# A change to a kernel

A Trainium2 kernel in raw Bass. Each change is traced through the code before it is run; then its result is given, and at the end why.

## The inputs

From the reference program:

~~~python
D_MODEL = 1024
BATCH = 1
SEQ = 512
DEPTH = 2
HEAD_DIM = 64
N_HEADS = D_MODEL // HEAD_DIM
SB_HEADS = N_HEADS // 2
NSA_HEADS = N_HEADS - SB_HEADS
NSA_KV_GROUPS = 2
FOX_HEADS = N_HEADS
CMP_LEN = 32
CMP_STRIDE = 16
SEL_LEN = 64
SEL_TOP = 16
WINDOW = 512
N_BRANCH = 3
Q_BLOCK = 128
ROPE_THETA = 500000.0
ROT_DIM = HEAD_DIM // 4
D_FF = 256 * ((8 * D_MODEL // 3 + 255) // 256)
CONV_WIDTH = 3
NORM_EPS = 1e-6
N_EVEN = (DEPTH + 1) // 2
N_ODD = DEPTH // 2
SB_W = SB_HEADS * HEAD_DIM
NSA_QW = NSA_HEADS * HEAD_DIM
NSA_KVW = NSA_KV_GROUPS * HEAD_DIM
EVEN_SPLITS = (SB_W, SB_W, SB_W, NSA_QW) + (NSA_KVW,) * 6 + (NSA_HEADS * N_BRANCH,)
EVEN_IN = sum(EVEN_SPLITS)
FOX_W = FOX_HEADS * HEAD_DIM
ODD_SPLITS = (FOX_W, FOX_W, FOX_W, FOX_HEADS)
ODD_IN = sum(ODD_SPLITS)
N_ATT_HEADS = 8
ATT_W = N_ATT_HEADS * HEAD_DIM
N_IDX_HEADS = 4
IDX_DIM = HEAD_DIM
INDEX_TOPK_MAX = 256
D_SSM = D_MODEL
SSM_HEAD_DIM = 64
N_SSM_HEADS = D_SSM // SSM_HEAD_DIM
N_GROUPS = 2
def setup_inputs(seed=0):
    out = dict(first_inputs(seed))
    for name, value in second_inputs(seed + 1).items():
        if name != "x":
            out[name + "_2"] = value
    return out
def setup_inputs(seed=0):
    import zlib
    import numpy as np
    out = dict(_drawn_inputs(seed))
    spreads = {}
    factors = {'attn_norm': 3.016,
     'ev_cmp_pos_k': 8.0,
     'ffn_conv_b': 3.983,
     'final_norm': 2.742,
     'b_ada_2': 2.801,
     'norm_g_2': 3.016,
     'conv_b_2': 8.0,
     'd_skip_2': 3.855,
     'ssm_norm_g_2': 4.88}
    for name, (base, spread) in spreads.items():
        noise = np.random.default_rng([zlib.crc32(name.encode()), seed]).standard_normal(out[name].shape)
        drawn = base * np.exp(spread * noise) if base else spread * noise
        out[name] = jnp.asarray(drawn.astype(out[name].dtype))
    for name, factor in factors.items():
        out[name] = (out[name] * factor).astype(out[name].dtype)
    return out
~~~

## The kernel

This version passes the check below. Parts that the changes do not touch are left out, as marked.

~~~python
from collections import namedtuple
from contextlib import ExitStack
import numpy as np
import concourse.bass as bass
from concourse import mybir
F32 = mybir.dt.float32
F32R = mybir.dt.float32r
BF16 = mybir.dt.bfloat16
ALU = mybir.AluOpType
ACT = mybir.ActivationFunctionType
AX = mybir.AxisListType
P = 128
D = 1024
KD = D // P
SEQ = 512
NT = SEQ // P
# ... lines 17 to 21 left out
D_FF = 2816
FC = D_FF // P
FH = FC // 2
NCMP = 31
CMP_LEN = 32
CMP_STRIDE = 16
TOPK = 128
RAW = 5
PARTS = 3
ARENA = 23040
# ... lines 32 to 37 stand in the diff
POOLS = (0, 1, 2), (3, 4, 5), (6, 7)
LAYERS = 2
# ... lines 40 to 47 stand in the diff
        for k in range(KD):
            tiles.append((name, layer, k * P, cols))
    def proj(name, layer, start, width):
        for i in range(0, width, P):
            full(name, layer, list(range(start + i, start + min(i + P, width))))
    def tall(name, layer, kt, first=0):
# ... lines 54 to 68 stand in the diff
    start = {"ksw": (ksl, kwn), "vsw": (vsl, vwn)}
    start.update({name: [at + n * P for n in range(4)] for name, at in (("sk", sk), ("sq", sq), ("sv", sv))})
    compress = [(name, 0, l * DH, "twice") for name in ("ev_cmp_w_k", "ev_cmp_w_v") for l in range(CMP_LEN)]
    for i, (name, n) in enumerate(EVEN):
        if name == "nq":
# ... lines 74 to 78 left out
        tiles += compress[2 * i * KD:2 * (i + 1) * KD]
# ... lines 80 to 87 left out
    for layer in range(LAYERS):
# ... lines 89 to 108 left out
def vec_layout():
    at, n = {}, 0
    for name, layer, cols in (
        [("attn_norm", l, KD) for l in range(2)] + [("ffn_norm", l, KD) for l in range(2)]
        + [("conv_w", (l, j), FC) for l in range(2) for j in range(3)] + [("conv_b", l, FC) for l in range(2)]
        + [("final_norm", 0, KD), ("pos_k", 0, CMP_LEN), ("pos_v", 0, CMP_LEN), ("b_f", 0, 1), ("c", 0, KD)]
        + [("b_ada", l, 24) for l in range(2)] + [("norm_g", l, KD) for l in range(2)]
        + [("xconv_w", (l, j), 12) for l in range(2) for j in range(4)] + [("xconv_b", l, 12) for l in range(2)]
# ... lines 117 to 119 left out
        at[name, layer] = n
# ... lines 121 to 196 left out
def finish(steps):
    if isinstance(steps, STEPS_TYPE):
        for _ in steps:
            pass
def spread(*counts):
    return [i for _, i in sorted(((step + 0.5) / n, i) for i, n in enumerate(counts) for step in range(n))]
def alternate(order, *parts):
    def program(functions):
        def run(eng):
            steps = [f(eng) if f else (i for i in ()) for f in functions]
# ... lines 207 to 220 left out
def woven(order, *parts):
    def program(functions):
        def run(eng):
            steps = [f(eng) if f else (i for i in ()) for f in functions]
# ... lines 225 to 237 left out
class Signal:
    def __init__(self, sem, known, final=False):
        self.sem, self.known, self.count, self.at = sem, known or {}, 0, {}
        self.final = final
    def mark(self, key=None, n=1):
        self.count += n
        assert key is None or key not in self.at, key
        self.at[key] = self.count
        return self.sem, n
    def __getitem__(self, key):
        return self.sem, self.known.get(key, 1) if not self.final else self.known[key]
class Banks:
    def __init__(self, places, signals, known):
        self.places, self.signals, self.known = places, signals, known or {}
        self.at, self.drained, self.last, self.turn, self.panel_of = {}, {}, {}, {}, {}
        self.last_panel = self.known.get("panel_of")
    def take(self, pe, key, pool=ALL_BANKS):
# ... lines 255 to 257 left out
        if place in self.last:
            name, count = self.known["drained"][self.last[place]] if self.known else (next(iter(self.signals)), 1)
            pe.wait_ge(self.signals[name].sem, count)
        self.last[place] = key
        self.at[key] = place
        return self.places[place]
    def __getitem__(self, key):
        return self.places[self.known["at"][key] if self.known else 0]
    def drain(self, key, name):
        self.drained[key] = (name, self.signals[name].count)
SIGNALS = ["bank_filled", "act_made", "dve_made", "pool_made"]
def build(nc, ins, out, known=None, final=False):
    stream_of, x_in, vec_in, cf_in, cb_in, rot_in = ins
    tiles = stream()
# ... lines 272 to 278 stand in the diff
        def sb(name, shape, dt=F32):
            return ctx.enter_context(nc.sbuf_tensor(name, shape, dt))
        ring = sb("ring", [P, RAW, KD, P])
        wparts = sb("wparts", [P, PARTS, 2, KD, P], F32R)
        xT = sb("xT", [P, KD, SEQ])
        hT = sb("hT", [P, 2, KD, SEQ], F32R)
        hv = sb("hv", [P, 4, SEQ])
# ... lines 286 to 297 left out
        signals = {name: Signal(ctx.enter_context(nc.semaphore(name)), known and known["signals"][name], final)
                   for name in SIGNALS}
        filled, act_made, dve_made, pool_made = (signals[n] for n in SIGNALS)
        places = dict(enumerate(psum))
        places[NBANK] = last_bank
        banks = Banks(places, signals, known)
# ... lines 304 to 322 left out
        def col(name, layer, k=0, parts=P):
            o = VEC[name, layer] + k
            return vec[0:parts, o:o + 1]
        class Area:
# ... lines 327 to 338 left out
            def take_r(self, *shape):
                at = self.at
# ... lines 341 to 351 left out
        tile_no = [0]
        def mm(pe, *args, done=None, ends=None, **kw):
            i = pe.matmul(*args, **kw)
            if done is not None:
                i.then_inc(*filled.mark(done))
                if ends is not None:
                    filled.at["panel", ends] = filled.count
            elif ends is not None:
                i.then_inc(*filled.mark(("panel", ends)))
            return i
        def tp(pe, *args, done=None):
            i = pe.transpose(*args)
            if done is not None:
                i.then_inc(*filled.mark(done))
            return i
# ... lines 367 to 372 stand in the diff
            ends = panel if j == KD - 1 else None
            if kinds[panel] == "split":
                if j == 0:
                    pe.wait_ge(*(pool_made if panel in lo_on_pool else dve_made)["w_lo", panel])
                slot = place[panel] % PARTS
                return (wparts[:, slot, 0, j, :], wparts[:, slot, 1, j, :]), ends
            if j == 0:
                landed(pe, panel)
            return ring[:, panel % RAW, j, :], ends
        def pe_linear(pe, key, n, rhs, rows, ready):
            finish(pe_linear_steps(pe, key, n, rhs, rows, ready))
        def pe_linear_steps(pe, key, n, rhs, rows, ready, pool=ALL_BANKS):
            bank = banks.take(pe, (key, n), pool)
            for k in range(rows):
                (hi, lo), ends = tile_of(pe)
                if ready:
                    pe.wait_ge(*ready(k))
                last = k == rows - 1
                mm(pe, bank[:, :], lhsT=hi, rhs=rhs[:, 0, k, :], start=(k == 0), stop=False)
                mm(pe, bank[:, :], lhsT=hi, rhs=rhs[:, 1, k, :], start=False, stop=False)
                mm(pe, bank[:, :], lhsT=lo, rhs=rhs[:, 0, k, :], start=False, stop=last,
                   done=(key, n) if last else None, ends=ends)
                if k in (2, 5):
                    yield
            banks.panel_of[key, n] = (tile_no[0] - 1) // KD
        def pe_turn(pe, key, n, src, width=P, pool=ALL_BANKS, made=act_made):
# ... lines 399 to 403 left out
        def turned_bank(key, n, width=P):
            return banks[key, "nat", n][:, 0:NT * width].rearrange("p (t w) -> p t w", t=NT)
        split_at = {"act": 0, "dve": 0, "pool": 0}
        def keep_up(eng, who, key, ahead=PARTS - 1):
# ... lines 408 to 411 left out
            while split_at[who] <= min(upto, len(splits) - 1):
# ... lines 413 to 418 left out
                if who == "act":
                    landed(eng, p)
                    if i >= PARTS:
                        eng.wait_ge(*filled["panel", splits[i - PARTS]])
# ... lines 423 to 434 left out
        def dve_stack_lo(dve, dst, hi, src, side, halves, mark):
            dve.wait_ge(*act_made[(*mark, "hi", side)])
            for half in halves:
                dve.tensor_tensor(dst[HALF[half], :], src[HALF[side], :], hi[HALF[side], :].bitcast(F32), ALU.subtract)\
                   .then_inc(*dve_made.mark((*mark, "lo", half)))
# ... lines 440 to 447 left out
        def dve_lo(dve, hi, lo, src, key):
            dve.wait_ge(*act_made[key, "hi"])
            dve.tensor_tensor(lo, src, hi.bitcast(F32), ALU.subtract).then_inc(*dve_made.mark((key, "lo")))
        Norm = namedtuple("Norm", "key slot gain free", defaults=(None, None))
        mean_of = small[:, 240:242]
        roots = small[:, 232:240]
        def act_square(act, key, src, k, ring, waits, scale=1.0, depth=4):
# ... lines 455 to 460 left out
        def pool_sum(pool, key, dst, ring, k, depth=4):
# ... lines 462 to 481 left out
        def act_root(act, key, r):
            act.wait_ge(*dve_made[key, "inv"])
            act.activation(r, r, ACT.Sqrt).then_inc(*act_made.mark((key, "root")))
# ... lines 485 to 490 left out
        def pe_all_partitions(pe, key, diagonal, pool=ALL_BANKS):
# ... lines 492 to 494 left out
        def act_keep(act, key, dst):
            act.wait_ge(*filled[key, "rep"])
            act.activation(dst, banks[key, "rep"][:, :], ACT.Copy).then_inc(*act_made.mark((key, "rstd")))
            banks.drain((key, "rep"), "act_made")
# ... lines 499 to 512 left out
        def dve_h(dve, norm, k, src):
            dve.wait_ge(*act_made[(norm.key, k), "hi"])
            dve.scalar_tensor_tensor(out=hT[:, 1, k, :], in0=src, scalar=col(*norm.gain, k),
                                     in1=hT[:, 0, k, :].bitcast(F32), op0=ALU.mult, op1=ALU.subtract)\
               .then_inc(*dve_made.mark(((norm.key, k), "lo")))
        def shifted_norm(key, gain, shift, free, sums=None):
            def act_part(act):
# ... lines 520 to 522 left out
                for k in range(KD):
                    act.wait_ge(*dve_made[key, "scaled", k])
# ... lines 525 to 530 left out
            def dve_part(dve):
# ... lines 532 to 534 left out
                dve.wait_ge(*filled[key, "rep"])
                dve.wait_ge(*free)
                for k in range(KD + 1):
                    if k < KD:
                        if k >= 4:
                            dve.wait_ge(*dve_made[(key, k - 4), "lo"])
                        dve.scalar_tensor_tensor(out=hv[:, k % 4, :], in0=xT[:, k, :], scalar=gain(k),
                                                 in1=banks[key, "rep"][:, :], op0=ALU.mult, op1=ALU.mult)\
                           .then_inc(*dve_made.mark((key, "scaled", k)))
                        if k == KD - 1:
                            banks.drain((key, "rep"), "dve_made")
                    if k:
                        j = k - 1
                        dve.wait_ge(*act_made[(key, j), "hi"])
                        dve.scalar_tensor_tensor(out=hT[:, 1, j, :], in0=hv[:, j % 4, :], scalar=shift(j),
                                                 in1=hT[:, 0, j, :].bitcast(F32), op0=ALU.add, op1=ALU.subtract)\
                           .then_inc(*dve_made.mark(((key, j), "lo")))
# ... lines 552 to 554 left out
        def softmax_maps(key, maps, Pb, PT, mx, sm, ready, two=ALL_BANKS, out=ALL_BANKS, dve_every=2):
# ... lines 556 to 618 left out
            def dve_part(dve):
                for i in range(M + 3):
# ... lines 621 to 640 left out
                    if i >= 3:
# ... lines 642 to 644 left out
                        dve.wait_ge(*(pool_made[key, "gated", j] if m["gate"] is not None else dve_made[key, "inv", j]))
# ... lines 646 to 660 left out
                        pool.tensor_tensor(sm(j), sm(j), maps[j]["gate"], ALU.mult)\
# ... lines 662 to 664 left out
        def turned(key, src, dst, n, waits, free=()):
# ... lines 666 to 710 left out
        def project(items, ready, rtmp, vt, table=None, vt_free=None, pool=ALL_BANKS, norm=None, first=False, summed=False):
# ... lines 712 to 726 left out
                    linear = pe_linear_steps(pe, it["key"], it["n"], hT, KD, ready if i == 0 else None, pool)
# ... lines 728 to 752 left out
            def drained(eng, i):
# ... lines 754 to 768 left out
                if norm is None:
                    eng.activation(dst, src, ACT.Copy, scale=it.get("scale", 1.0)).then_inc(*made.mark(mark))
                else:
                    r = rstd[0:src.shape[0], norm.slot, :]
                    eng.scalar_tensor_tensor(out=dst, in0=src, scalar=it.get("scale", 1.0), in1=r, op0=ALU.mult,
                                             op1=ALU.mult).then_inc(*made.mark(mark))
# ... lines 775 to 807 left out
            def dve_part(dve):
                for i, it in enumerate(items):
# ... lines 810 to 819 left out
                    if it["kind"] != "own" and norm is not None:
# ... lines 821 to 826 left out
                    keep_up(pool, "pool", (it["key"], it["n"]))
                    yield
                    yield
                    yield
                yield
# ... lines 832 to 838 stand in the diff
            def act_part(act):
                if nxt and nxt.free is not None:
                    act.wait_ge(*nxt.free)
                for n in range(KD):
                    keep_up(act, "act", (key, n))
                    if nxt and nxt.gain is not None:
                        act.wait_ge(*dve_made[key, "x", n])
                        act_h(act, nxt, n, xT[:, n, :])
                    if nxt:
                        depth = 2 if also else 4
                        act_square(act, nxt.key, xT, n, hv, [dve_made[key, "x", n]], depth=depth)
                    if also:
                        act_square(act, also.key, xT, n, hv[:, 2:4, :], [], scale=col(*also.gain, n), depth=2)
            def dve_part(dve):
                for n in range(KD + 1):
                    if n < KD:
                        dve_bank(dve, (key, n))
                        bank, x = banks[key, n][:, :], xT[:, n, :]
                        if scale is not None:
                            if n >= 2:
                                dve.wait_ge(*dve_made[key, "x", n - 2])
                            dve.tensor_tensor(tmp[:, n % 2, :], bank, scale, ALU.mult)\
                               .then_inc(*dve_made.mark((key, "scaled", n)))
                            banks.drain((key, n), "dve_made")
                            dve.wait_ge(*dve_made[key, "scaled", n])
                            i = dve.tensor_tensor(x, x, tmp[:, n % 2, :], ALU.add)
                        elif gate is None:
                            i = dve.tensor_tensor(x, x, bank, ALU.add)
                        else:
                            i = dve.scalar_tensor_tensor(out=x, in0=bank, scalar=gate(n), in1=x, op0=ALU.mult,
                                                         op1=ALU.add)
# ... lines 870 to 875 stand in the diff
                for n in range(KD):
                    if nxt:
                        pool_sum(pool, nxt.key, rstd[:, nxt.slot, :], hv, n, 2 if also else 4)
                    if also:
                        pool_sum(pool, also.key, also.slot, hv[:, 2:4, :], n, 2)
            return act_part, pe_part, dve_part, pool_part
        def act_conv_start(act, key, n, cv, src, w, b):
            act.activation(cv, src, ACT.Identity, bias=b, scale=w).then_inc(*act_made.mark((key, "tap", n)))
# ... lines 884 to 892 left out
        def rope_parts(key, n, dst, table, width=SEQ, pool=ALL_BANKS, made=act_made):
# ... lines 894 to 899 left out
            def dve_part(dve, tmp):
# ... lines 901 to 906 left out
                dve.tensor_tensor(dst, dst, tmp, ALU.add).then_inc(*dve_made.mark((key, "roped", n)))
            return pe_part, dve_part
        prog = {"act": [], "pe": [], "dve": [], "pool": []}
        def then(parts=None, **kw):
            if parts is not None:
                for e, f in zip(("act", "pe", "dve", "pool"), parts):
                    prog[e].append(f)
            for e, f in kw.items():
                prog[e].append(f)
# ... lines 916 to 929 left out
        def pool_means(pool):
            pool.memset(mean_of[:, 0:1], 1.0 / D).then_inc(*pool_made.mark("mean_d"))
            pool.memset(mean_of[:, 1:2], 2.0 / D).then_inc(*pool_made.mark("means"))
        h0 = Norm("h0", 0, ("attn_norm", 0))
        def act_x(act):
            for t in range(NT):
                act.wait_ge(x_landed[t], 16)
                act.activation(squares[:, t, :], x_nat[:, t, :], ACT.Square, scale=D ** -0.5,
# ... lines 938 to 949 stand in the diff
                    keep_up(act, "act", ("kvc", 0), 1)
            for k in range(2, KD, 2):
                act.wait_ge(*dve_made[("h0", k), "lo"])
                act.activation(xT[:, k, :], banks["x", k][:, :], ACT.Copy).then_inc(*act_made.mark(("x", k)))
                banks.drain(("x", k), "act_made")
            act.wait_ge(cf_landed, 16)
        def dve_x(dve):
            dve.wait_ge(ident_landed, 16)
            dve.wait_ge(vec_landed, 16)
            for t in range(NT):
                dve.wait_ge(*act_made["h0", "mean", t])
            r = roots[:, 0:NT]
            dve.tensor_scalar(r, mean0, EPS, None, ALU.add).then_inc(*dve_made.mark(("h0", "eps")))
            dve.wait_ge(*dve_made["h0", "eps"])
            dve.reciprocal(r, r).then_inc(*dve_made.mark(("h0", "inv")))
# ... lines 965 to 971 stand in the diff
                banks.drain(("x", k), "dve_made")
            dve.wait_ge(cf_landed, 16)
        def pool_x(pool):
            pool.wait_ge(cf_landed, 16)
        then(act=act_x, pe=pe_x, dve=dve_x, pool=pool_means)
        then(pool=pool_x)
# ... lines 978 to 981 left out
        onat = A.take(NT, D)
# ... lines 983 to 1015 left out
        then(dve=dve_rot)
        then(project(items_kv, h_at("h0"), rtmp, vt, ROPE8, norm=h0, first=True, summed=True))
        def dve_kin(dve):
            for n, name in enumerate(("pos_k", "pos_v")):
# ... lines 1020 to 1022 left out
                for half in range(2):
                    ls = slice(half * CMP_STRIDE, (half + 1) * CMP_STRIDE)
                    first = half * CMP_STRIDE
# ... lines 1026 to 1032 left out
        then(dve=dve_kin, pool=pool_blocks)
        rope_c = rope_parts("kcr", 0, kcr[:, 0:NCMP], ("perm8", cst("cosc"), cst("sinc")), NCMP, (3,))
        def pe_compress(pe):
            for step in range(2 * CMP_LEN // KD):
                n, first = divmod(step * KD, CMP_LEN)
# ... lines 1038 to 1214 left out
        for b, qt, h in MAPS:
# ... lines 1216 to 1218 left out
            maps.append(dict(
# ... lines 1220 to 1225 left out
                gate=gates[:, qt, 3 * h + 1 + b:3 * h + 2 + b],
# ... lines 1227 to 1234 left out
        def pe_sb(pe):
            def scores(h, kt):
                side = h % 2
                pe.wait_ge(*act_made["sq", h, "hi", 1 - side])
                pe.wait_ge(*dve_made["sk", h, "lo", 1 - side])
                pe.wait_ge(*dve_made["sq", h, "lo", 1])
# ... lines 1241 to 1260 left out
            def values(h):
                for kt in range(NT):
                    pe.wait_ge(*act_made["a", h, kt])
                pe.wait_ge(*dve_made["sv", "turned", h // 2])
                bank = banks.take(pe, ("so", h), (NBANK,))
                for qt in range(NT):
                    for kt in range(qt + 1):
                        mm(pe, bank[:, qt * DH:(qt + 1) * DH], lhsT=aa[kt][:, (qt - kt) * P:(qt - kt + 1) * P],
                           rhs=sv[:, kt, h * DH:(h + 1) * DH], start=(kt == 0), stop=(kt == qt),
                           done=("so", h) if (qt, kt) == (NT - 1, NT - 1) else None)
# ... lines 1271 to 1279 left out
        def act_sb(act):
            def head(h, kt):
# ... lines 1282 to 1286 left out
                act.activation(za[kt], za[kt], ACT.Exp, scale=-1.0).then_inc(*act_made.mark(("z2", h, kt)))
# ... lines 1288 to 1358 left out
        then(alternate(order, project(items, None, rtmp, vt, ROPE8, pool=(4, 5, 6), norm=h0),
                       (act_compress, pe_compress, dve_compress), (act_sb, pe_sb, dve_sb, pool_sb),
                       stacks(EARLY_STACKS), (act_cmp, pe_cmp, dve_cmp), nsa, stacks(LATE_STACKS)))
        oT = Area().take_r(2, KD, SEQ)
        then(act=lambda act: keep_up(act, "act", ("mix0", 0)), dve=lambda dve: keep_up(dve, "dve", ("mix0", 0)))
# ... lines 1364 to 1368 left out
        then(act=lambda act: act.activation(csil, vec[:, VEC["c", 0]:VEC["c", 0] + KD], ACT.Silu)
             .then_inc(*act_made.mark("csil")))
        def ffn(layer, norm, nxt, arena_free):
            key = f"f{layer}"
            scale = rstd[:, norm.slot, :]
            A = Area()
            gT = A.take_r(2, FH, SEQ)
# ... lines 1376 to 1379 left out
            tmp = A.take(2, SEQ)
            also = Norm("xs", A.take(SEQ), ("final_norm", 0)) if layer else None
            def dve_ada(dve, step):
                l, b, k = step
                panel = ada_panel[step]
                landed(dve, panel)
                w = ring[:, panel % RAW, :, :].rearrange("p a b -> p (a b)")
                if k == 0:
                    dve.wait_ge(*act_made["csil"])
                    if b:
                        dve.wait_ge(*filled["mod", l, b - 1])
                    i = dve.tensor_scalar(acc, w, csil[:, 0:1], None, ALU.mult)
                else:
                    dve.wait_ge(*dve_made["ada", l, b, k - 1])
                    i = dve.scalar_tensor_tensor(out=acc, in0=w, scalar=csil[:, k:k + 1], in1=acc, op0=ALU.mult,
                                                 op1=ALU.add)
                i.then_inc(*dve_made.mark(("ada", l, b, k)))
                dve_made.at["ada panel", panel] = dve_made.count
            def pe_ada(pe, l, b):
                pe.wait_ge(*dve_made["ada", l, b, KD - 1])
                bank = banks.take(pe, ("mod", l, b))
                for i in range(KD):
                    mm(pe, bank[:, i:i + 1], lhsT=acc[:, i * P:(i + 1) * P], rhs=cst("ones")[:, 0:1], start=True,
                       stop=True, done=("mod", l, b) if i == KD - 1 else None)
            def dve_mod(dve, l, b):
                dve.wait_ge(*filled["mod", l, b])
                o = VEC["b_ada", l] + KD * b
                m = 24 * l + KD * b
                dve.tensor_tensor(mod[:, m:m + KD], banks["mod", l, b][:, 0:KD], vec[:, o:o + KD], ALU.add)\
                   .then_inc(*dve_made.mark(("mod", l, b)))
                banks.drain(("mod", l, b), "dve_made")
                if b == 1:
                    dve.wait_ge(*dve_made["mod", l, b])
                    o = VEC["norm_g", l]
                    dve.scalar_tensor_tensor(out=gsc[:, 8 * l:8 * l + 8], in0=mod[:, m:m + KD], scalar=1.0,
                                             in1=vec[:, o:o + 8], op0=ALU.add, op1=ALU.mult)\
                       .then_inc(*dve_made.mark(("gsc", l)))
                    dve.wait_ge(*dve_made["gsc", l])
                    if l == 0:
                        o = VEC["final_norm", 0]
                        dve.tensor_tensor(ggsc, gsc[:, 0:KD], vec[:, o:o + KD], ALU.mult)\
# ... lines 1421 to 1427 stand in the diff
                    for n in chunks:
                        steps = pe_linear_steps(pe, (key, "a"), n, hT, KD, h_at(key) if n == 0 else None)
                        next(steps), next(steps)
                        if n == 0:
                            pe_rms_sums(pe, norm)
                        finish(steps)
                        steps = pe_linear_steps(pe, (key, "b"), n, hT, KD, None)
                        next(steps)
# ... lines 1436 to 1443 stand in the diff
                    act.wait_ge(*dve_made[key, "g", n])
                    act_hi(act, gT[:, 0, n % FH, :], sl[:, n % 3, :], (key, "g", n))
                def act_part(act):
                    if first == 0:
                        act.wait_ge(*arena_free)
                    for n in chunks:
                        if n > first:
# ... lines 1451 to 1460 left out
                        if n >= 3:
                            act.wait_ge(*dve_made[(key, "g", n - 3), "lo"])
# ... lines 1463 to 1466 left out
                def dve_part(dve):
                    def lo(n):
# ... lines 1469 to 1471 left out
                    for n in chunks:
# ... lines 1473 to 1480 left out
                        if n > first:
                            lo(n - 1)
                        dve_conv_taps(dve, (key, "a"), n, cv[:, n % 3, :], an[:, n % 3, :],
                                      [col("conv_w", (layer, 1), n), col("conv_w", (layer, 0), n)])
# ... lines 1485 to 1487 left out
                           .then_inc(*dve_made.mark((key, "g", n)))
                        banks.drain(((key, "b"), n), "dve_made")
                        if n - 1 in complete:
                            dve_mod(dve, layer, complete[n - 1])
                        for step in ada_steps(layer, n):
# ... lines 1493 to 1503 stand in the diff
        h1 = Norm("h1", 0, ("attn_norm", 1), filled[("f0", "b"), FC - 1])
        ffn(0, f0, h1, filled["mix0", KD - 1])
        def act_rot(act):
            act.wait_ge(*dve_made["nq", "roped", 3])
            act.dma_start(rot[:, :, :].rearrange("p a b -> p (a b)"), rot_in[:, 2 * SEQ:4 * SEQ]).then_inc(rot_landed, 16)
        then(act=act_rot)
# ... lines 1510 to 1512 left out
        v1 = A.take(NT, D)
        onat1 = A.take(NT, D)
# ... lines 1515 to 1520 left out
        def act_f(act):
# ... lines 1522 to 1524 left out
            act.activation(lf[0:16, :], lf[0:16, :], ACT.Exp, scale=-1.0).then_inc(*act_made.mark("f2"))
# ... lines 1526 to 1536 left out
        def dve_cum(dve):
# ... lines 1538 to 1555 left out
            dve.tensor_copy(parts3[64:80, :], rest[0:16, :]).then_inc(*dve_made.mark("lo"))
# ... lines 1557 to 1564 left out
        def dve_q1(dve, c):
            for side in range(2):
                if c >= 2:
                    dve.wait_ge(*filled["fox", "s", 8 * (c - 2) + 4 * side + 3])
                at = stack_of(c, side)
# ... lines 1570 to 1574 left out
        def dve_k1(dve, c):
            for side in range(2):
                at = stack_of(c, side)
# ... lines 1578 to 1583 left out
        then(act=lambda act: act.wait_ge(*filled[("f0", "y"), KD - 1]), dve=lambda dve: dve.wait_ge(*filled[("f0", "y"), KD - 1]))
        then(project(items[:4], h_at("h1"), None, vt1, norm=h1, first=True))
        then(act=act_f, dve=dve_cum)
        maps = []
        for h in range(16):
            c, side = divmod(h, 2)
            at = stack_of(c, side)
# ... lines 1591 to 1614 left out
        def act_xn(act):
            act.wait_ge(*dve_made["r2"])
            act.activation(roots, roots, ACT.Sqrt).then_inc(*act_made.mark(("L0h", "root")))
# ... lines 1618 to 1635 left out
        def pool_y(pool, k):
            if k == 0:
                pool.wait_ge(*act_made["xn", "rstd"])
                pool.wait_ge(*dve_made[("L0h", KD - 1), "lo"])
# ... lines 1640 to 1643 left out
        then(pe=pe_xn, act=act_xn, dve=dve_xn)
        ROPE32 = ("perm32", rot[:, 0, :], rot[:, 1, :])
        def block2(l, nxt, hfree, arena_free):
# ... lines 1647 to 1657 left out
            xbc = A.take(12, SEQ)
# ... lines 1659 to 1675 left out
            def act_vdw(act):
                act.wait_ge(*filled[K + "vdw", 0])
                bank = banks[K + "vdw", 0]
                act.activation(vt_wi[0:4, :], bank[96:100, :], ACT.Copy, scale=0.5).then_inc(*act_made.mark((K + "wi", "T", 0)))
# ... lines 1680 to 1701 left out
            then(act=lambda act: act.wait_ge(*arena_free), dve=lambda dve: dve.wait_ge(*arena_free))
            if l == 0:
                then(dve=lambda dve: dve.wait_ge(rot_landed, 32))
            then(project(items, h_at(hk), rtmp, vt, ROPE32))
            then(act=act_swap)
            def conv(chunks, silu_now, pool=ALL_BANKS):
                def pe_conv(pe):
                    for n in chunks:
                        linear = pe_linear_steps(pe, K + "xbc", n, hT, KD, None, pool)
# ... lines 1711 to 1713 left out
                def silu(act, n):
                    act.wait_ge(*dve_made[K + "xbc", "taps", n, 2])
                    act.activation(xbc[:, n, :], xbc[:, n, :], ACT.Silu).then_inc(*act_made.mark((K + "xbc", "silu", n)))
# ... lines 1717 to 1729 left out
                def dve_conv(dve):
                    for n in chunks:
# ... lines 1732 to 1734 left out
                        dve_conv_taps(dve, K + "xbc", n, xbc[:, n, :], banks[K + "xbc", n][:, :],
                                      [xw(2, n), xw(1, n), xw(0, n)])
                        banks.drain((K + "xbc", n), "dve_made")
# ... lines 1738 to 1745 left out
            def late_silu(act):
                for n in CONVS[EARLY:]:
                    act.wait_ge(*dve_made[K + "xbc", "taps", n, 2])
                    act.activation(xbc[:, n, :], xbc[:, n, :], ACT.Silu).then_inc(*act_made.mark((K + "xbc", "silu", n)))
# ... lines 1750 to 1753 left out
            def act_dt(act):
# ... lines 1755 to 1758 left out
                act.activation(t, t, ACT.Exp, scale=-1.0).then_inc(*act_made.mark(K + "d2"))
# ... lines 1760 to 1821 left out
            def dve_top(dve):
                dve.wait_ge(*dve_made[K + "sc", NT - 1, 3])
                for qt in range(1, NT):
# ... lines 1825 to 1827 left out
                    for r in range(TOPK // 8):
                        if r:
                            dve.wait_ge(*dve_made[K + "rep", qt, r - 1])
# ... lines 1831 to 1850 left out
            for qt in range(NT):
                for h in range(8):
# ... lines 1853 to 1858 left out
                    maps.append(dict(qk=[(q[r, h // 2, qt * P:W], k_of[h % 2][:, 0:W])], width=W, masks=ms,
                                     v=lambda t: v[:, t, :], out=onat[:, qt, h * DH:(h + 1) * DH],
                                     gate=None, add=None))
# ... lines 1862 to 1988 left out
            def pool_queries(pool):
                for i, _ in enumerate(queries_pool(pool)):
                    n, step = divmod(i, 3)
# ... lines 1992 to 2003 left out
            first = 3 * len(later) + 2 + 3 * EARLY - index_steps
# ... lines 2005 to 2024 left out
            st = A.take(3, D)
# ... lines 2026 to 2032 left out
            def pe_ssd(pe):
                for n in range(KD):
                    pe.wait_ge(*act_made[K + "xbc", "silu", n])
# ... lines 2036 to 2065 left out
                for c in range(KD):
                    if c == 0:
# ... lines 2068 to 2071 left out
                        pe.wait_ge(*dve_made[K + "st", NT - 2, 1])
# ... lines 2073 to 2090 left out
            def act_ssd(act):
# ... lines 2092 to 2095 left out
                for h in range(16):
# ... lines 2097 to 2100 left out
                    elif h >= 2:
                        act.wait_ge(*filled[K + "st", NT - 2, 1])
# ... lines 2103 to 2114 left out
            def dve_ssd(dve):
# ... lines 2116 to 2123 left out
                for t in range(NT - 1):
                    if t < FIRST:
                        keep_up(dve, "dve", (K + "z", t))
                    for g in range(2):
                        d = xd[:, t, g * 512:(g + 1) * 512].rearrange("p (h c) -> p h c", h=8)
                        dve.wait_ge(*dve_made[K + "xd", t, g])
                        if t:
                            dve.wait_ge(*filled[K + "st", t - 1, g])
                        dve.tensor_tensor(xds[:, g, :].rearrange("p (h c) -> p h c", h=8), d, heads_of(None, t, g, 2),
                                          ALU.mult).then_inc(*dve_made.mark((K + "xds", t, g)))
                    for g in range(2):
                        dst = st[:, t, g * 512:(g + 1) * 512]
                        bank = banks[K + "st", t, g][:, :]
                        if t == 0:
                            dve.wait_ge(*filled[K + "st", t, g])
                            dve.tensor_copy(dst, bank).then_inc(*dve_made.mark((K + "st", t, g)))
                        else:
                            dve.wait_ge(*act_made[K + "cd"])
                            dve.wait_ge(*dve_made[K + "st", t - 1, g])
# ... lines 2143 to 2147 left out
                            dve.wait_ge(*filled[K + "st", t, g])
                            dve.tensor_tensor(dst, dst, bank, ALU.add).then_inc(*dve_made.mark((K + "st", t, g)))
                        banks.drain((K + "st", t, g), "dve_made")
# ... lines 2151 to 2186 left out
            ys_hi = Area(xbc_at).take_r(KD, SEQ)
            ys_lo = Area().take_r(KD, SEQ)
            oa = Area(xbc_at + KD * SEQ).take_r(4, SEQ), Area(oT_at).take_r(4, SEQ)
            gn = K + "gn"
# ... lines 2191 to 2199 left out
            def pool_gate(pool):
                for k in range(KD):
                    pool.wait_ge(*act_made[gn, "sq", k])
                    g, j = divmod(k, 4)
                    dst = rstd[:, g, :]
                    if j > 1:
                        pool.wait_ge(*pool_made[gn, "sum", k - 1])
                    if j:
                        pool.tensor_tensor(dst, sq2[:, k - 1, :] if j == 1 else dst, sq2[:, k, :], ALU.add)\
                            .then_inc(*pool_made.mark((gn, "sum", k)))
            def act_gate(act):
                act.wait_ge(*filled[K + "y", KD - 1])
                for i in range(KD):
# ... lines 2213 to 2224 left out
                    act.activation(sq2[:, i, :], xbc[:, i, :], ACT.Square).then_inc(*act_made.mark((K + "gn", "sq", i)))
# ... lines 2226 to 2235 left out
            then(pe=pe_gate, act=act_gate, dve=dve_gate, pool=pool_gate)
            AHEAD = {0: "ya", 4: "gla"}
            def root_of(g):
                return roots[:, NT * g:NT * g + NT]
            def act_gn(act):
                for k in range(KD):
                    if k in AHEAD:
                        keep_up(act, "act", (K + AHEAD[k], 0))
                    if k == 0:
                        act_root(act, (gn, 0), root_of(0))
                        act_root(act, (gn, 1), root_of(1))
# ... lines 2247 to 2269 stand in the diff
                    pe.wait_ge(*dve_made[(K + "oa", k), "lo"])
                oa_in, ys_in = Pair(*oa), Pair(ys_hi, ys_lo)
                for n in range(0, KD, 2):
                    for m in (n, n + 1):
                        pe_linear(pe, K + "ya", m, oa_in, 4, None)
                    if n == 0:
                        pe_spread(pe, 0)
# ... lines 2277 to 2285 stand in the diff
                    for m in (n, n + 1):
                        keep_up(act, "act", (K + "ya", m))
                    for m in (n, n + 1):
                        for j, key in enumerate(("gla", "gls")):
                            act_bank(act, (K + key, m))
                            if m >= 2:
                                act.wait_ge(*dve_made[(K + "mg", m - 2), "lo"])
# ... lines 2293 to 2295 left out
                        keep_up(act, "act", (K + "ys", m))
# ... lines 2297 to 2360 left out
        def dve_out(dve):
# ... lines 2362 to 2374 left out
            first = roots[:, NT:2 * NT]
            dve.wait_ge(*filled["first", "ms"])
            dve.tensor_scalar(first, banks["first", "ms"][:, 0:NT], EPS, None, ALU.add).then_inc(*dve_made.mark("first"))
            banks.drain(("first", "ms"), "dve_made")
            dve.wait_ge(*dve_made["first"])
            dve.wait_ge(*filled["fin", "ms"])
            dve.tensor_tensor(r_fin, first, banks["fin", "ms"][:, 0:NT], ALU.add).then_inc(*dve_made.mark(("fin", "eps")))
# ... lines 2382 to 2397 left out
        then(pe=pe_out, act=act_out, dve=dve_out, pool=pool_out)
# ... lines 2399 to 2401 left out
        def _(sp):
            for t in range(NT):
                sp.dma_start(x_nat[:, t, :], x_in[t * P:(t + 1) * P, :]).then_inc(x_landed[t], 16)
            for i in range(n_panels):
                if i >= RAW:
# ... lines 2407 to 2409 left out
                    sp.wait_ge(*(lo_made["w_lo", old] if kind == "split" else filled["panel", old] if kind == "PE"
# ... lines 2411 to 2424 left out
        def _(act):
# ... lines 2426 to 2430 left out
        def _(pe):
# ... lines 2432 to 2434 left out
        def _(dve):
# ... lines 2436 to 2438 left out
        def _(pool):
# ... lines 2440 to 2442 left out
    return {"signals": {n: dict(s.at) for n, s in signals.items()}, "at": dict(banks.at),
            "drained": dict(banks.drained), "panel_of": dict(banks.panel_of)}
def pack_stream(inputs):
    tiles = stream()
    assert len(tiles) % KD == 0
    a = np.zeros((len(tiles) // KD, P, KD, P), np.float32)
    for t, (name, layer, row, cols) in enumerate(tiles):
# ... lines 2450 to 2482 left out
    for name, src in (("pos_k", "ev_cmp_pos_k"), ("pos_v", "ev_cmp_pos_v")):
# ... lines 2484 to 2488 left out
def kernel(**inputs):
# ... lines 2490 to 2496 left out
    def program(known, final=False):
# ... lines 2498 to 2502 left out
    _, known = program(None)
    _, known = program(known)
    nc, _ = program(known, final=True)
    r = run(nc, [{n + "_dram": a for n, a in arrays.items()}], core_ids=[0])
    return np.asarray(r.results[0]["out_dram"]).reshape(1, SEQ, D)
~~~

## The check

Each version is built for the chip and then run in the instruction-level simulator with its race detector on. The run must end, and the outputs must be finite and agree with the reference within bounds. A version can fail by a data race, a semaphore race, a deadlock, NaN or inf, wrong values, a read of memory that it has not written, or a refusal by the build. The simulator fills memory that was never written with NaN and refuses most reads of bytes that still belong to an earlier tile. The race detector takes semaphore waits and drains, with what follows from them, as order. Queue order serves between TensorE's matmuls and transposes, except in the row-tile case below; on another engine it does not order a compute instruction's write after an earlier compute instruction's read, whatever the distance. It also counts as data races, when nothing orders them, two engines on one PSUM bank and 32-partition quadrant, reads included; two matmuls from different row tiles of one tiling mode into one bank and quadrant; and two Pool instructions in which different Q7 cores both read or both write the same 16 partitions, the cores being counted from each operand's start partition. A wait on an engine's compute instruction covers its earlier compute instructions. Most reads of SBUF or PSUM bytes last written under another tensor's name are refused, padding included.

## Change 1, to the kernel above

~~~diff
--- before.py
+++ after.py
@@ -32,6 +32,7 @@
 NBANK = 7
 CONVS = (8, 9, 10, 11, 0, 1, 2, 3, 4, 5, 6, 7)
 EARLY = 5
+ADA_BETWEEN = {1: 2, 3: 5, 5: 8}
 TAIL = 5
 DSA_EVERY = 4
 ALL_BANKS = tuple(range(NBANK))
@@ -40,8 +41,10 @@
 EVEN = [("sk", 0), ("sq", 0), ("sv", 0), ("sk", 1), ("sq", 1), ("nq", 0), ("nq", 1), ("sv", 1), ("sk", 2), ("sq", 2), ("nq", 2)]
 EVEN += [("sv", 2), ("nq", 3), ("sk", 3), ("sq", 3), ("gates", 0), ("sv", 3), ("ksw", 0), ("ksw", 1), ("vsw", 0), ("vsw", 1)]
 def ada_steps(layer, n):
-    first = 2 * n if n < 2 else n + 2
-    return [(layer, j // KD, j % KD) for j in range(first, first + (2 if n < 2 else 1))]
+    step = n if n < FH else n + len(ADA_BETWEEN)
+    return [(layer, step // KD, step % KD)] if step < 3 * KD else []
+def ada_between(layer):
+    return [(layer, (FH + i) // KD, (FH + i) % KD) for i in range(len(ADA_BETWEEN))]
 def stream():
     tiles = []
     def full(name, layer, cols):
@@ -54,15 +57,20 @@
         for n in range(KD):
             for k in range(first, first + kt):
                 tiles.append((name, layer, k * P, list(range(n * P, n * P + P))))
+    def modulation(steps):
+        return [("w_ada_2", l, k * P, list(range(b * D + i * P, b * D + i * P + P))) for l, b, k in steps for i in range(KD)]
     def ffn(layer):
         for n in range(FC):
             proj("ffn_w_in", layer, n * P, P)
             proj("ffn_w_in", layer, D_FF + n * P, P)
-            for l, b, k in ada_steps(layer, n):
-                for i in range(KD):
-                    tiles.append(("w_ada_2", l, k * P, list(range(b * D + i * P, b * D + i * P + P))))
+            tiles.extend(modulation(ada_steps(layer, n)))
             if n % FH == FH - 1:
+                at = len(tiles)
                 tall("ffn_w_out", layer, FH, n + 1 - FH)
+                if n == FH - 1:
+                    for panel, step in reversed(list(zip(ADA_BETWEEN.values(), ada_between(layer)))):
+                        after = at + (panel + 1) * KD
+                        tiles[after:after] = modulation([step])
     sq, sk, sv, nq, kc, vc, ksl, vsl, kwn, vwn, g = 0, 512, 1024, 1536, 2048, 2176, 2304, 2432, 2560, 2688, 2816
     proj("ev_w_in", 0, kc, P)
     proj("ev_w_in", 0, vc, P)
@@ -272,7 +280,8 @@
     kinds = ["PE" if t[0].startswith("ev_cmp") else "DVE" if t[0] == "w_ada_2" else "split" for t in tiles[::KD]]
     place = np.cumsum([k == "split" for k in kinds]) - 1
     splits = [p for p, k in enumerate(kinds) if k == "split"]
-    ada_panel = dict(zip([st for l in range(2) for n in range(FC) for st in ada_steps(l, n)],
+    ada_panel = dict(zip([st for l in range(2) for n in range(FC)
+                          for st in ada_steps(l, n) + (ada_between(l) if n == FH - 1 else [])],
                          [p for p, k in enumerate(kinds) if k == "DVE"]))
     n_tiles = stream_of.shape[0] * KD
     with ExitStack() as ctx:
@@ -367,6 +376,8 @@
         def landed(eng, panel):
             eng.wait_ge(panel_landed[panel % RAW], 16 * (panel // RAW + 1))
         def tile_of(pe):
+            while kinds[tile_no[0] // KD] == "DVE":
+                tile_no[0] += KD
             t = tile_no[0]
             tile_no[0] += 1
             panel, j = divmod(t, KD)
@@ -832,7 +843,7 @@
             return act_part, pe_part, dve_part, pool_part
         def item(key, n, kind, dst=None, **kw):
             return dict(key=key, n=n, kind=kind, dst=dst, **kw)
-        def back_to_x(key, src, rows, ready, nxt, gate=None, scale=None, tmp=None, also=None):
+        def back_to_x(key, src, rows, ready, nxt, gate=None, scale=None, tmp=None, also=None, do=None):
             def pe_part(pe):
                 for n in range(KD):
                     pe_linear(pe, key, n, src, rows, ready if n == 0 else None)
@@ -870,6 +881,8 @@
                         i.then_inc(*dve_made.mark((key, "x", n)))
                         if scale is None:
                             banks.drain((key, n), "dve_made")
+                        if do is not None:
+                            do(dve, n)
                     if n and nxt and nxt.gain is not None:
                         dve_h(dve, nxt, n - 1, xT[:, n - 1, :])
             def pool_part(pool):
@@ -938,12 +951,12 @@
                                accum_out=mean0[:, t:t + 1]).then_inc(*act_made.mark(("h0", "mean", t)))
             act.wait_ge(vec_landed, 16)
             keep_up(act, "act", ("kvc", 0), 0)
-            act_root(act, "h0", roots[:, 0:NT])
             for k in range(KD):
                 act.wait_ge(*filled["x", k])
                 act_h(act, h0, k, banks["x", k][:, :])
+                if k == 3:
+                    act_root(act, "h0", roots[:, 0:NT])
                 if k == 0:
-                    act.wait_ge(*dve_made[("h0", 0), "lo"])
                     act.activation(xT[:, 0, :], banks["x", 0][:, :], ACT.Copy).then_inc(*act_made.mark(("x", 0)))
                     banks.drain(("x", 0), "act_made")
                 if k == 5:
@@ -965,7 +978,7 @@
             keep_up(dve, "dve", ("kvc", 0), 0)
             for k in range(KD):
                 dve_h(dve, h0, k, banks["x", k][:, :])
-                if k == 3:
+                if k == 5:
                     dve_diagonal(dve, "h0", r, rstd[:, 0, :])
             for k in range(1, KD, 2):
                 dve.tensor_copy(xT[:, k, :], banks["x", k][:, :]).then_inc(*dve_made.mark(("x", k)))
@@ -1421,7 +1434,6 @@
                            .then_inc(*dve_made.mark("ggsc"))
                         dve.wait_ge(*dve_made["ggsc"])
             complete = {n: b for n in range(FC) for _, b, k in ada_steps(layer, n) if k == KD - 1}
-            final = max(complete)
             def parts(first):
                 chunks = range(first, first + FH)
                 def pe_part(pe):
@@ -1436,8 +1448,6 @@
                         if n == 0:
                             pe_rms_spread(pe, norm)
                         finish(steps)
-                        for _ in ada_steps(layer, n):
-                            tile_no[0] += KD
                         if n - 1 in complete:
                             pe_ada(pe, layer, complete[n - 1])
                 def act_g(act, n):
@@ -1493,11 +1503,12 @@
                             dve_ada(dve, step)
                     lo(chunks[-1])
                 return act_part, pe_part, dve_part
+            def dve_between(dve, n):
+                if n in ADA_BETWEEN:
+                    dve_ada(dve, ada_between(layer)[list(ADA_BETWEEN).index(n)])
             then(parts(0))
-            then(back_to_x((key, "y0"), gT, FH, lambda k: dve_made[(key, "g", k), "lo"], None, scale=scale, tmp=tmp))
+            then(back_to_x((key, "y0"), gT, FH, lambda k: dve_made[(key, "g", k), "lo"], None, scale=scale, tmp=tmp, do=dve_between))
             then(parts(FH))
-            if final == FC - 1:
-                then(pe=lambda pe: pe_ada(pe, layer, complete[final]), dve=lambda dve: dve_mod(dve, layer, complete[final]))
             then(back_to_x((key, "y"), gT, FH, lambda k: dve_made[(key, "g", FH + k), "lo"], nxt, scale=scale, tmp=tmp,
                            also=also))
             return also
@@ -2247,23 +2258,25 @@
                     act.wait_ge(*dve_made[gn, "scaled", k])
                     act_hi(act, ys_hi[:, k, :], hv[:, k % 4, :], (K + "ys in", k))
             def dve_gn(dve):
-                for k in range(KD):
+                for k in range(KD + 1):
                     if k in AHEAD:
                         keep_up(dve, "dve", (K + AHEAD[k], 0))
                     if k == 0:
                         for g in range(2):
                             dve_inverse(dve, (gn, g), root_of(g))
                             dve_diagonal(dve, (gn, g), root_of(g), rstd[:, g, :])
-                    g = k // 4
-                    dve.wait_ge(*filled[(gn, g), "rep"])
-                    if k >= 4:
-                        dve.wait_ge(*dve_made[(K + "ys in", k - 4), "lo"])
-                    dve.scalar_tensor_tensor(out=hv[:, k % 4, :], in0=xbc[:, k, :], scalar=col("ssm_g", l, k),
-                                             in1=banks[(gn, g), "rep"][:, :], op0=ALU.mult, op1=ALU.mult)\
-                       .then_inc(*dve_made.mark((gn, "scaled", k)))
-                    if k % 4 == 3:
-                        banks.drain(((gn, g), "rep"), "dve_made")
-                    dve_lo(dve, ys_hi[:, k, :], ys_lo[:, k, :], hv[:, k % 4, :], (K + "ys in", k))
+                    if k < KD:
+                        g = k // 4
+                        dve.wait_ge(*filled[(gn, g), "rep"])
+                        if k >= 4:
+                            dve.wait_ge(*dve_made[(K + "ys in", k - 4), "lo"])
+                        dve.scalar_tensor_tensor(out=hv[:, k % 4, :], in0=xbc[:, k, :], scalar=col("ssm_g", l, k),
+                                                 in1=banks[(gn, g), "rep"][:, :], op0=ALU.mult, op1=ALU.mult)\
+                           .then_inc(*dve_made.mark((gn, "scaled", k)))
+                        if k % 4 == 3:
+                            banks.drain(((gn, g), "rep"), "dve_made")
+                    if k:
+                        dve_lo(dve, ys_hi[:, k - 1, :], ys_lo[:, k - 1, :], hv[:, (k - 1) % 4, :], (K + "ys in", k - 1))
             then(act=act_gn, dve=dve_gn)
             def pe_merge(pe):
                 for k in range(4):
@@ -2277,9 +2290,11 @@
                         pe_group(pe, 1)
                     for m in (n, n + 1):
                         pe_linear(pe, K + "gla", m, hT, KD, None)
+                        steps = pe_linear_steps(pe, K + "gls", m, hT, KD, None)
+                        next(steps), next(steps)
                         if m == 0:
                             pe_spread(pe, 1)
-                        pe_linear(pe, K + "gls", m, hT, KD, None)
+                        finish(steps)
                         pe_linear(pe, K + "ys", m, ys_in, KD, lo_of(K + "ys in") if m == 0 else None)
             def act_merge(act):
                 for n in range(0, KD, 2):
~~~

### Trace

**Step 1. Inventory, in diff order.**
- `ADA_BETWEEN = {1: 2, 3: 5, 5: 8}` is new.
- `ada_steps` and `ada_between` redistribute the 24 modulation steps of each layer.
- `stream` inserts three `w_ada_2` panels inside the first `ffn_w_out` run.
- `ada_panel` enumerates the steps through a new expression.
- `tile_of` skips panels of kind "DVE", replacing a manual skip in the FFN `pe_part`.
- `back_to_x` gains `do`, called on the Vector queue. It touches `acc`, ring slots and `dve_made`.
- `act_x` moves `act_root` to k == 3 and removes the wait on `dve_made[("h0", 0), "lo"]`. It touches PSUM bank ("x", 0), `xT` and `roots`.
- `dve_x` moves `dve_diagonal` from k == 3 to k == 5.
- The `final` handling goes, and `y0` receives `dve_between`.
- `dve_gn` is skewed by one trip over `hv`, `ys_hi` and `ys_lo`.
- `pe_merge` runs two parts of `gls` 0 before `pe_spread(pe, 1)`.

**Step 2. Are all 24 steps present once?** With FH = 11, n = 0..10 gives steps 0..10. The between list gives 11, 12, 13. Then n = 11..20 gives 14..23, and n = 21 gives step 24, which is rejected by `step < 3 * KD`. All 24 occur once.

**Step 3. Does the stream order match `ada_panel`?** `tall` emits 88 tiles, which is 11 panels. Insertions go from the back: step 13 at `at + 72`, step 12 at `at + 48`, step 11 at `at + 24`. Calling the first tall panel A, the order is A..A+2, step 11 at A+3, tall 3..5 at A+4..A+6, step 12 at A+7, tall 6..8, step 13 at A+11, and tall 9 and 10 at A+12 and A+13. Step 10 stands at A-1. The dictionary lists step 10, then 11, 12, 13 at n = FH - 1, then 14. The orders agree.

**Step 4. Does PE skip properly?** In `y0`, chunk n = 2 uses tall tiles 22..32. After tile 23, `tile_no` stands at the start of A+3, kind "DVE", and the `while` adds 8. In mid-panel the kind is "split", so nothing is skipped. `panel_of` uses `tile_no[0] - 1`, read before the next skip, so it names the right panel.

**Step 5. Can the ring of 5 deadlock?** Step 11 runs after (y0, 1). Loading A+8 needs A+3 released. Chunk 1 ends in tall tile 21, panel A+2; two splits ahead is A+5, below A+8. Step 12 runs after n = 3: tile 43 is in A+6, two ahead is A+9, below A+12. Step 13 runs after n = 5: tile 65 is in A+10, two ahead is A+13, below A+16. Landing of A+3 needs only A-2 released, an earlier split. With the printed default `ahead=PARTS - 1`, no cycle appears.

**Step 6. Is `acc` safe, and are the sums finished?** `complete` becomes {7: 0, 12: 1, 20: 2}, so `pe_ada` and `dve_mod` run at n = 8, 13 and 21. The last is inside `parts(FH)`, so the removed `final` block has nothing left to do. Step 8 overwrites `acc` after `dve.wait_ge(*filled["mod", l, b - 1])`. Layer 1's step 0 follows `dve_mod(dve, 0, 2)`, which waited on `filled["mod", 0, 2]`. Each between step waits on `dve_made["ada", l, b, k - 1]`. The accumulator chain is ordered.

**Step 7. Moved root and diagonal.** `act_root` waits on `dve_made["h0", "inv"]`, which DVE issues before its loop, so Act at k = 3 gets it. In its loop DVE at k = 5 has needed only Act's "hi" for k ≤ 5, and Act issues the root after hi 3. There is no circular wait.

**Step 8. What did the removed wait at k == 0 protect?** Act now issues:
`act_h(act, h0, 0, banks["x", 0][:, :])`, which yields ("h0", 0) "hi", then at once `act.activation(xT[:, 0, :], banks["x", 0][:, :], ACT.Copy)`.
DVE's first trip is `dve_h(dve, h0, 0, banks["x", 0][:, :])`. It waits on `act_made[(norm.key, k), "hi"]` and then reads `in0=src`, the same bank across the same partitions. That wait orders DVE's read after the hi activation, but hi comes before the Copy. Does anything order the Copy and DVE's read? Act's next wait, `filled["x", 1]`, stands behind the Copy. `dve_h` has no wait on `act_made["x", 0]`. The former line made Act hold the Copy until DVE's lo had completed, and it is gone. The later loop still waits `dve_made[("h0", k), "lo"]` before each even copy with k ≥ 2.

The PSUM page of the Trainium skill states that ScalarE and VectorE on one bank and quadrant at once raise `PSUM_COLLISION`, reads with reads included. The check counts that pair as a data race. Both engines become free to start on completion of the same hi instruction, so the overlap is also likely in time.

**Step 9. Is reuse of that bank affected as well?** `banks.drain(("x", 0), "act_made")` records only Act's count. The next taker of this place waits for that count and may then write. Formerly Act's Copy stood behind DVE's lo, so the count implied it. Now that count alone leaves a PE write unordered with DVE's read. Which banks `pe_x` takes stands in left-out lines.

**Step 10. `dve_gn` skew.** k = 0 scales slot 0. k = 1 scales slot 1 and then makes lo 0. k = 4 waits on lo 0, issued at k = 1, then rewrites `hv` slot 0; lo 0 had waited on Act's hi 0, so both readers are done. k = 7 scales, and k = 8 makes lo 7. The rep bank for g = 0 drains at k = 3, which is the last use of g = 0. The buffer use is ordered.

**Step 11. `pe_merge`.** `gls` 0 now needs its split panel before the rep of group 1. DVE at k = 4 runs `keep_up` for ("gla", 0), two splits ahead, which covers the following gls panel before its wait on rep 1. Act does the same. The takes of gls 0 and rep 1 swap in order. The full take sequence includes left-out lines, so it is not settled further.

**Step 12. Weighing.** The modulation rearrangement and the gn skew hold up in the printed code. The lost wait in `act_x` leaves ScalarE and VectorE reading PSUM bank ("x", 0) without order, at the very start and on every schedule, and no printed line restores it. Values would probably still agree in simulation, so the detector's report is the expected first failure: a data race in the form of a PSUM bank conflict.

Verdict before the run: it fails with a data race (chance of passing: 4 in 100).

### Result

The version failed with a data race.

~~~text
PsumBankConflict: PSUM bank conflict (core 0): DVE READ(bank0) and the earlier Activation READ(bank0) both use PSUM bank 0, partitions 0-31, and nothing orders them: the earlier instruction is Activation instruction #9 and engine DVE is only synchronized with Activation instructions through #8.
Prior Instruction I-859 : ACT Activation out=[dt.float32@xT_set:[[4096, 128], [1, 512]]] in=[dt.float32@bank0_set:[[512, 128], [1, 512]], 0, 1, 0] func=ActivationFunctionType.Copy  update:S[act_made]++1
Current Instruction I-18512 : DVE TensorScalarPtr wait:S[act_made]>=6 out=[dt.float32r@hT_set+4096:[[8192, 128], [1, 512]]] in=[dt.float32@bank0_set:[[512, 128], [1, 512]], dt.float32@vecs_set:[[517, 128], [1, 1]], dt.float32@hT_set:[[8192, 128], [1, 512]]] op0=AluOpType.mult reverse0=False op1=AluOpType.subtract reverse1=False apply_transpose=False is_tensor_scalar_addr=False is_scalar_tensor_tensor=True is_tensor_tensor_scan=False negate_second_output=False  update:S[dve_made]++1
~~~

## Trying a fix

Step 8 found it: Activation instruction #9 is the Copy of `banks["x", 0]` into `xT`; DVE's `dve_h` read waits only for `act_made` 6, covering #8. The removed wait on `("h0", 0)` "lo" must return; that also restores step 9's drain ordering.

~~~diff
--- before.py
+++ after.py
@@ -958,4 +958,5 @@
                     act_root(act, "h0", roots[:, 0:NT])
                 if k == 0:
+                    act.wait_ge(*dve_made[("h0", 0), "lo"])
                     act.activation(xT[:, 0, :], banks["x", 0][:, :], ACT.Copy).then_inc(*act_made.mark(("x", 0)))
                     banks.drain(("x", 0), "act_made")
~~~

The wait puts the Copy after DVE's read, and the drain count then covers both readers before a later writer takes the bank. No cycle arises: that read needs only the first hi, while the moved root and diagonal come later on both queues. The remaining risk is a fault hidden behind this early stop, in the panel insertion or in the changed order of `gls` 0 and rep 1, whose surroundings are left out. Chance of passing: 84 in 100.

The patched version passed the check.

The run confirms that the restored wait clears the conflict and that no other fault hid behind it in the simulator; the patched version was not run on a chip. It cures the fault by keeping the two reads apart. It gives up one part of the change: Act's Copy of chunk 0, and the queue behind it, again wait for DVE's first lo. The moved root and diagonal stay.

## Why change 1 failed

The deciding rule is in the PSUM page of the Trainium skill: two engines must not be on one bank and 32-partition quadrant at once, reads against reads included. A shared producer orders neither of its readers against the other. Before the change, the wait on `("h0", 0)` "lo" kept them apart.

A chip is exposed too: the page reports `PSUM_COLLISION`, status 1004 and mostly wrong data for overlapping ScalarE and VectorE reads.

The trace in hindsight. The verdict before the run was right, and step 8 decided it and holds: it asked what the removed wait protected and found no wait between the two readers.

Step 9 rests on left-out lines of `pe_x` for the reuse of the place. No message names it, and the restored wait again makes Act's drain count imply that DVE's lo 0 is done. Steps 5 and 11 also rest on left-out lines, of `keep_up` and, for step 11, of the bank sequence. The patched version adds only the restored wait to the failing one and passes, so the doubts about the modulation panels, the ring, the `dve_gn` skew and the `gls` order are settled for the simulator.

To carry over. When a cross-engine wait is removed in front of a PSUM access, check whether another engine reads or writes the same bank and quadrant. A shared producer does not order two readers, and read against read is a conflict there.
